# A change to a kernel

A Trainium2 kernel in raw Bass. Each change is traced through the code before it is run; then its result is given, and at the end why.

## The inputs

From the reference program:

~~~python
D_MODEL = 1024
BATCH = 1
SEQ = 512
DEPTH = 1
D_BRANCH = 512
N_BRANCHES = 3
EPS = 1e-6
GMLP_CHUNK = 128
GMLP_GROUPS = 4
GMLP_GDIM = D_BRANCH // GMLP_GROUPS
GLA_HEADS = 4
GLA_DK = D_BRANCH // 2 // GLA_HEADS
GLA_DV = D_BRANCH // GLA_HEADS
GLA_GATE_RANK = 16
GLA_GATE_TAU = 16.0
GLA_CHUNK = 64
DSA_HEADS = 4
DSA_HDIM = D_BRANCH // DSA_HEADS
DSA_IDX_HEADS = 4
DSA_IDX_DIM = 64
DSA_QBLOCK = 128
DSA_TOPK_MAX = 256
N_BUCKETS = 32
MAX_DISTANCE = 128
N_GROUPS = 4
EXPERTS_PER_GROUP = 4
N_EXPERTS = N_GROUPS * EXPERTS_PER_GROUP
D_EXPERT = 256
TOPK_IN_GROUP = 2
IN_SIZES = (
    D_BRANCH, D_BRANCH,
    GLA_HEADS * GLA_DK, GLA_HEADS * GLA_DK,
    GLA_HEADS * GLA_DV, GLA_HEADS * GLA_DV,
    GLA_GATE_RANK,
    DSA_HEADS * DSA_HDIM, DSA_HEADS * DSA_HDIM, DSA_HEADS * DSA_HDIM,
    DSA_IDX_HEADS * DSA_IDX_DIM, DSA_IDX_DIM, DSA_IDX_HEADS,
    N_BRANCHES * D_MODEL,
)
N_IN = sum(IN_SIZES)
MIX_WIDTH = D_MODEL
HEAD_DIM = 64
NSA_HEADS = 8
CONV_K = 3
def setup_inputs(seed=0):
    out = dict(first_inputs(seed))
    for name, value in second_inputs(seed + 1).items():
        if name != "x":
            out[name + "_2"] = value
    return out
def setup_inputs(seed=0):
    import zlib
    import numpy as np
    out = dict(_drawn_inputs(seed))
    spreads = {}
    factors = {'gmlp_ln_g': 5.03,
     'gmlp_ln_b': 32.152,
     'gmlp_b_s': 3.288,
     'gla_b_gate': 6.562,
     'gla_norm_g': 3.509,
     'dsa_qnorm_g': 8.0,
     'dsa_knorm_g': 8.0,
     'rel_bias': 2.714,
     'b_branch_gate': 4.902,
     'b_group': 49.258,
     'b_router': 55.357}
    for name, (base, spread) in spreads.items():
        noise = np.random.default_rng([zlib.crc32(name.encode()), seed]).standard_normal(out[name].shape)
        drawn = base * np.exp(spread * noise) if base else spread * noise
        out[name] = __import__('jax').numpy.asarray(drawn.astype(out[name].dtype))
    for name, factor in factors.items():
        out[name] = (out[name] * factor).astype(out[name].dtype)
    return out
~~~

## The kernel

This version passes the check below. Parts that the changes do not touch are left out, as marked.

~~~python
from contextlib import ExitStack
import numpy as np
import concourse.bass as bass
from concourse import mybir
from concourse.alu_op_type import AluOpType as ALU
ACT = mybir.ActivationFunctionType
F32 = mybir.dt.float32
F32R = mybir.dt.float32r
U32 = mybir.dt.uint32
I32 = mybir.dt.int32
AX = mybir.AxisListType
P = 128
# ... lines 13 to 23 left out
BANKS = 6
# ... lines 25 to 34 left out
CONST = {"ident": 128, "ones": 128, "causal": 128, "noadm": 128, "band": 128, "levels": 8 * 128, "cmpmask": ST * 32,
# ... lines 36 to 44 left out
CON, NCONST = offsets(CONST)
# ... lines 46 to 56 left out
NPIECES = sum(n for _, n in STREAM)
KIND = []
for _name, _n in STREAM:
    for _ in range(_n):
        KIND.append("mod" if _name.startswith("mod") else "split")
MOE_AT = sum(n for name, n in STREAM[:[name for name, _ in STREAM].index("moe0")])
# ... lines 63 to 82 left out
for _n, _piece in enumerate((t, j) for t in PAIR_TASKS for j in range(MOE_PIECES)):
    ORDER.append(_piece)
    for _ in range(GAPS.get(_n, 0)):
# ... lines 86 to 113 left out
def build(nc, stream, xT, memT, cols_d, rows_d, const_d, wsT, gate2_d, relT, onehot, router_d,
          cw1_d, cw2_d, peT, out):
    ctx = ExitStack()
    with ctx:
        sems = {}
        def sem(name):
            if name not in sems:
                sems[name] = ctx.enter_context(nc.semaphore("s_" + name))
            return sems[name]
        def sb(name, shape, dt=F32):
            return ctx.enter_context(nc.sbuf_tensor("b_" + name, shape, dt))
# ... lines 125 to 133 left out
        con = sb("con", [P, NCONST])
# ... lines 135 to 145 left out
        ps = ctx.enter_context(nc.psum_tensor("ps", [P, BANKS + 2, 512], F32))
# ... lines 147 to 159 left out
        ident = con[:, CON["ident"]:CON["ident"] + P]
        ones = con[:, CON["ones"]:CON["ones"] + P]
        causal = con[:, CON["causal"]:CON["causal"] + P]
        noadm = con[:, CON["noadm"]:CON["noadm"] + P]
        band = con[:, CON["band"]:CON["band"] + P]
        levelmask = tiles(con[:, CON["levels"]:CON["levels"] + LEVELS * P], LEVELS)
        cmpmask = tiles(con[:, CON["cmpmask"]:CON["cmpmask"] + ST * 32], ST)
# ... lines 167 to 183 left out
        rstds = [rstd, ar(8192, 512), ps[:, 7, :]]
        summand = ps[:, 6, :]
# ... lines 186 to 207 left out
        qs = tiles(ar(2048, 1024), 2)
# ... lines 209 to 258 left out
        def route(name, n=4):
            at_ = CON["route"] + ROUTE[name]
            return con[:, at_:at_ + n]
# ... lines 262 to 313 left out
        bank_groups = {"main": list(range(BANKS)), "out": [BANKS, BANKS + 1], "side": [], "logits": [], "turned": []}
        turn = {group: 0 for group in bank_groups}
        released_by = {}
# ... lines 317 to 350 left out
            return KD * m + (min(KD, 3 * part) if m < 12 and CONV_UNITS[m] == 3 else 4 * part)
        CONV_END = conv_over(11)
        HALVES = 4
        OUT_FROM = CONV_END + 2
        def out_half_steps_by(i):
            return max(0, 4 * HALVES * (i - OUT_FROM + 1) // (len(units2) + ULAG + 1 - OUT_FROM))
        def out_half_over(m):
            return min(i for i in range(len(units2) + ULAG + 1) if out_half_steps_by(i) >= 4 * m + 4)
        last_job = {"dsa": {job[1]: i for i, job in enumerate(jobs1)}}
        TLAG = 3
        def heads(ap):
            return ap[:, :, 0:P].rearrange("p g (j n) -> p g j n", j=4)[:, :, :, 0:NCMP]
        def acts_by(t, e):
            return sum(TASK_BLOCKS[u] for u, _ in ACTS[:ACTS.index((t, e)) + 1])
        def staged_by(t, h):
            return sum(TASK_BLOCKS[u] for u, _ in STAGES[:STAGES.index((t, h)) + 1])
        RSTDS_BY_N0 = 1 + 4 + 8 + 1
        TURNED_BEHIND = {(0, 1): (1, (0, 1)), (0, 2): (1, (2,)), (0, 3): (1, (3,)),
                         (1, 1): (2, (0,)), (1, 3): (2, (1,)), (1, 5): (2, (2,)), (1, 7): (2, (3,)),
                         (1, 10): (4, (0,)), (1, 11): (4, (1,)), (2, 1): (4, (2,)), (2, 3): (4, (3,)),
                         (2, 5): (3, (0,)), (2, 7): (3, (1,)), (2, 9): (3, (2,)), (2, 11): (3, (3,))}
        Y_BEHIND = {9: (0, 1), 10: (2, 3, 4), 11: (5, 6, 7)}
        SLOT_ORDER = [0, 1, 2, 4, 3]
        block = ctx.enter_context(nc.Block())
        @block.tensor
        def _(pe):
            def open_bank(key, frees, group="main", times=1, by=None):
                b = bank_groups[group][turn[group] % len(bank_groups[group])]
                turn[group] += 1
                if b in released_by:
                    pe.wait_ge(sem(released_by[b][0]), released_by[b][1])
                if by is None:
                    by = handed[frees] = handed.get(frees, 0) + times
                released_by[b] = frees, by
                bank_of[key] = b
                return ps[:, b, :]
            def open_pair(key, frees, group, times=1):
                b = bank_groups[group][turn[group] % len(bank_groups[group])]
                turn[group] += 1
                for one in (b, b + 1):
                    if one in released_by:
                        pe.wait_ge(sem(released_by[one][0]), released_by[one][1])
                handed[frees] = handed.get(frees, 0) + times
                for one in (b, b + 1):
                    released_by[one] = frees, handed[frees]
                bank_of[key] = b
                return ps[:, b:b + 2, :]
            def share_banks(**groups):
# ... lines 399 to 404 stand in the diff
            def weight_tile():
                if here["tile"] == PIECE:
                    here["tile"] = 0
                    here["piece"] += 1
                if here["tile"] % PART == 0:
                    split_part(here["tile"] // PART)
                n, slot = here["tile"], here["piece"] % SPLIT_SLOTS
                here["tile"] += 1
                return slot, n * P
            def piece_over(ins, *keys):
                mark(ins, *keys)
                piece_end.append(marks[0])
            def three(o, ahi_, alo_, bhi_, blo_, start, stop):
                pe.matmul(o, ahi_, bhi_, start=start, stop=False)
                pe.matmul(o, ahi_, blo_, start=False, stop=False)
                return pe.matmul(o, alo_, bhi_, start=False, stop=stop)
            def linear(key, outs, nk, hi, lo, k0, frees, split_key=None, n=S, ready=0, behind=None):
                outs = list(outs)
                if split_key and 2 * nk == PIECE:
                    here["piece"] += 1
                    slot = here["piece"] % SPLIT_SLOTS
                    o = [open_bank((key, m), frees(m) if callable(frees) else frees) for m in outs[:2]]
                    for k in range(nk):
                        if k >= ready:
                            pe.wait_ge(sem("lo"), SPLITS[split_key] + k - ready + 1)
                        for i in range(2):
                            if (i * nk + k) % PART == 0:
                                split_part((i * nk + k) // PART)
                            c = (i * nk + k) * P
                            ins = three(o[i][:, 0:n], whi[:, slot, c:c + P], wlo[:, slot, c:c + P],
                                        hi[:, k0 + k, 0:n], lo[:, k0 + k, 0:n], k == 0, k == nk - 1)
                            if k == nk - 1:
                                (piece_over if i else mark)(ins, (key, outs[i]))
                    if behind:
                        behind(outs[1])
                    outs, split_key = outs[2:], None
                for m in outs:
                    o = open_bank((key, m), frees(m) if callable(frees) else frees)
                    for k in range(nk):
                        if split_key and m == outs[0]:
                            pe.wait_ge(sem("lo"), SPLITS[split_key] + k + 1)
                        slot, c = weight_tile()
                        ins = three(o[:, 0:n], whi[:, slot, c:c + P], wlo[:, slot, c:c + P],
                                    hi[:, k0 + k, 0:n], lo[:, k0 + k, 0:n], k == 0, k == nk - 1)
                        keys = [(key, m)] if k == nk - 1 else []
                        if here["tile"] == PIECE:
                            piece_over(ins, *keys)
                        elif keys:
# ... lines 453 to 483 left out
            def norm_sum(key, n, width=S, group="main"):
                o = open_bank(key, "mean_square_read", group)
                for k in range(n):
                    pe.wait_ge(sem("squares"), len(squares) + 1)
                    ins = pe.matmul(o[:, 0:width], ones, sq[len(squares) % 2][:, 0:width],
# ... lines 489 to 491 left out
            def linear_summed(outs, tile_of, hi, lo, split_key, sum_key, ahead=None, added=False):
# ... lines 493 to 500 left out
                for k in range(KD):
                    if ahead and k + 2 < KD:
                        ahead(k + 2)
                    pe.wait_ge(sem("lo"), SPLITS[split_key] + k + 1)
                    for i, (key, _) in enumerate(outs):
                        n, t = tile_of(k, i)
                        here["piece"] = first + n
                        if t % PART == 0:
                            split_part(t // PART)
                        slot, c = (first + n) % SPLIT_SLOTS, t * P
                        ins = three(o[key], whi[:, slot, c:c + P], wlo[:, slot, c:c + P],
                                    hi[:, k, :], lo[:, k, :], k == 0, k == KD - 1)
                        used[n] = used.get(n, 0) + 1
                        keys = [key] if k == KD - 1 else []
                        if used[n] == PIECE:
                            piece_over(ins, *keys)
                        elif keys:
                            mark(ins, *keys)
                    if added:
                        continue
                    pe.wait_ge(sem("squares"), len(squares) + 1)
                    ins = pe.matmul(total, ones, sq[len(squares) % 2], start=k == 0, stop=k == KD - 1)
                    mark(ins, *([sum_key] if k == KD - 1 else []))
                    squares.append(marks[0])
                if added:
                    norm_product(sum_key, KD)
            def by_tiles(k, i):
                return i // 2, (i % 2) * KD + k
            def by_rows(k, i):
                return k // 4, (k % 4) * 4 + i
            def norm_product(key, n, group="main"):
                square_base[key] = len(squares), adds[0]
                assert len(squares) % 2 == 0 and n % 2 == 0
                adds[0] += n - 2
                o = open_bank(key, "mean_square_read", group)
                pe.wait_ge(sem("squares_added"), adds[0])
                pe.matmul(o[:, :], ones, square_at(key, 0), start=True, stop=False)
                pe.wait_ge(sem("squares"), len(squares) + n)
                mark(pe.matmul(o[:, :], ones, square_at(key, n - 1), start=False, stop=True), key)
                squares.extend([marks[0]] * n)
            def mod_products(lo_, hi_):
                for n in range(lo_, hi_):
                    pe.wait_ge(sem("mod_used"), 2 * n + 2)
                    o = open_bank(("mod", n), "mod_read")
                    for m in range(4):
                        ins = pe.matmul(o[:, m:m + 1], accmod(n)[:, m * P:(m + 1) * P], ones[:, 0:1],
                                        start=True, stop=True)
                    mark(ins, ("mod", n))
            pe.wait_ge(sem("const_in"), 16)
# ... lines 550 to 555 stand in the diff
                o = open_bank(("vec", i), "vec_read")
                mark(pe.matmul(o[0:12, 0:n], Yf[0:33, 2048:2060], Yf[0:33, 2060 + c0:2060 + c0 + n],
                               start=True, stop=True), ("vec", i))
            linear("au", range(4), KD, hhi, hlo, 0, "gelu_u")
            linear("gqk", range(2), KD, hhi, hlo, 0, "gla_qk")
            mod_products(4, 5)
            linear("gqk", range(2, 4), KD, hhi, hlo, 0, "gla_qk")
# ... lines 563 to 568 stand in the diff
            pe.wait_ge(sem("gate2_in"), 16)
            for a in range(2):
                o = open_bank(("z", a), "z_read")
                mark(pe.matmul(o[:, 0:S], g2[:, a * P:(a + 1) * P], misc[0:16, :], start=True, stop=True), ("z", a))
            o = open_bank("iw", "iw_read")
            for T in range(ST):
                ins = pe.transpose(o[:, T * P:(T + 1) * P], misc[:, T * P:(T + 1) * P], ident)
            mark(ins, "iw")
            linear_tokens("gv", 512, hhi, hlo, "gla_v")
            mod_products(8, 10)
            for g in range(4):
                if g == 0:
                    pe.wait_ge(sem("ln_done"), 4)
                    pe.wait_ge(sem("spatial_masked"), 1)
                o = open_bank(("mix", g), "mix_read")
                for c in range(ST):
                    ins = pe.matmul(o[:, c * P:(c + 1) * P], gv_[:, c, g * P:(g + 1) * P], wsm[:, g, :],
                                    start=True, stop=True)
                mark(ins, ("mix", g))
            def merge(n, hi, lo, k0, split_key, between=()):
                step = dict(between)
                for half in range(2):
                    m = 4 * half
                    for i in (0, 2):
                        linear(("gate", n), range(m + i, m + i + 2), KD, hhi, hlo, 0, "gate_read")
                        if (half, i) in step:
                            step[half, i]()
                    if half == 0:
                        pe.wait_ge(sem("lo"), SPLITS[split_key] + 4)
                    linear(("up", n), range(m, m + 4), 4, hi, lo, k0, "up_read")
                    if (half, 4) in step:
                        step[half, 4]()
            def attn_of(h, c):
                at_ = ((h % 2) * 8 + 2 * c + h // 2) * P
                return attn[:, at_:at_ + P]
            def level(lv):
                if lv < LEVELS - 1:
                    pe.wait_ge(sem("level_scaled"), 2 * (lv + 1))
                qk_q, qk_k = (qs, ksc) if lv < LEVELS - 1 else (qg, kg)
                for n in range(4):
                    o = open_bank(("level", lv, n), "level_read")
                    r = slice(64 * (n % 2), 64 * (n % 2) + 64)
                    for i in range(4):
                        cs = slice((2 * (n // 2) + i // 2) * P, (2 * (n // 2) + i // 2 + 1) * P)
                        ins = pe.matmul(o[:, i * P:(i + 1) * P], qk_k[r, i % 2, cs], qk_q[r, i % 2, cs],
                                        start=True, stop=True)
                    mark(ins, ("level", lv, n))
            merge(0, ahi, alo, 0, "ya", {(0, 4): lambda: level(0), (1, 0): lambda: level(1), (1, 2): lambda: level(2),
# ... lines 617 to 620 left out
            share_banks(main=[6, 7, 0, 1, 2, 3, 4, 5])
# ... lines 622 to 629 left out
            share_banks(main=[4, 5, 6, 7, 0, 1, 2])
# ... lines 631 to 640 left out
            share_banks(main=[0, 1, 2, 4])
            pe.wait_ge(sem("state"), 3)
            pe.wait_ge(sem("level_read"), 4 * LEVELS)
            for h in range(4):
                r = slice(64 * (h % 2), 64 * (h % 2) + 64)
                o = open_bank(("og", h), "og_read")
                for c in range(ST):
# ... lines 648 to 650 left out
                    if c:
                        ins = pe.matmul(o[:, cs], state[r, c - 1, (h // 2) * P:(h // 2 + 1) * P],
                                        qs[r, h // 2, cs], start=False, stop=True)
# ... lines 654 to 660 left out
            share_banks(side=[0, 1, 2, 4])
            index_products(1)
            share_banks(main=[5])
            linear("dk", [0], KD, hhi, hlo, 0, "dk_read")
            share_banks(main=[6, 7])
            mod_products(10, 12)
            share_banks(main=[3, 6])
# ... lines 668 to 670 left out
            share_banks(main=[7, 6, 3])
# ... lines 672 to 675 left out
            share_banks(main=[0, 1, 2, 4, 6, 3])
# ... lines 677 to 679 left out
            share_banks(main=[5, 0, 1, 2, 3, 4], side=[])
            share_banks(side=[6, 7])
            def qk_norms(h):
                norm_sum(("sum_dq", h), 1, group="side")
                norm_sum(("sum_dk", h), 1, group="side")
            merge(1, ahi, alo, 4, "yb", {(0, 0): lambda: qk_norms(0), (0, 2): lambda: qk_norms(1),
                                         (0, 4): lambda: qk_norms(2), (1, 0): lambda: qk_norms(3)})
            def attention(jobs, name, logits, values, out_key, out_open):
                outs = {}
                for i in range(len(jobs) + TLAG + 1):
                    if i < len(jobs):
                        o = open_bank((name, i), name + "_logits_read")
                        mark(logits(o, jobs[i]), (name, i))
# ... lines 693 to 709 left out
            def pair_attention(units, name, logits, values, beside=None):
                frees, times = ("mem_exp", 2) if name == "mem" else (name + "_logits_read", 1)
                for i in range(len(units) + ULAG + 1):
                    if i < len(units):
                        o = open_pair((name, i), frees, "logits", times)
                        mark(logits(o, units[i]), (name, i))
# ... lines 716 to 718 left out
                    if 0 <= n < len(units):
                        kind, T, _, nt, w = units[n]
                        pe.wait_ge(sem(name + "_probs"), n + 1)
                        o = open_pair((name + "T", n), name + "_probsT", "turned")
# ... lines 723 to 729 left out
                    if n >= 0:
# ... lines 731 to 737 left out
                        ins = values(ps[:, bank_of[key], :], units[n], probsT[name][n % len(probsT[name])])
                        mark(ins, key, (name + "V", n))
            def dsa_logits(o, job):
                _, T, h, nt, w = job
                return pe.matmul(o[:, 0:w], dq[:, h, T * P:(T + 1) * P], dk[:, h, 0:w], start=True, stop=True)
            def dsa_values(o, job, pt):
                _, T, h, nt, w = job
# ... lines 745 to 756 left out
            share_banks(main=[0, 1, 2], side=[3], rows=[4, 5, 6, 7])
            pe.wait_ge(sem("mod_read"), 12)
            o = open_bank("router_shift", "router_read", "side")
            for k in range(KD):
                ins = pe.matmul(o[:, 0:20], mod[:, 24 + k:25 + k].to_broadcast([P, P]), router[:, k, :],
                                start=k == 0, stop=k == KD - 1)
            mark(ins, "router_shift")
            def routed(k):
                if k == 0:
                    open_bank("router", "router_read", "side")
                o = ps[:, bank_of["router"], :]
# ... lines 768 to 773 left out
            def h2_turned(T, half, group):
                o = open_bank(("h2_tok", T, half), "h2_tok", group)
# ... lines 776 to 778 left out
            def routed_behind(m):
                for i in {1: (), 2: (0,), 3: (1, 2)}.get(m, (m - 1,)):
                    routed(i)
            linear("wout", range(KD), KD, hhi, hlo, 0, "wout_read", "merged", behind=routed_behind)
            square_base["sum_h2"] = len(squares), adds[0]
            adds[0] += KD - 2
            o = open_bank("sum_h2", "mean_square_read")
            pe.wait_ge(sem("squares_added"), adds[0])
            for T in range(ST):
                pe.matmul(o[:, T:T + 1], sq[0][:, T * P:(T + 1) * P], ones[:, 0:1], start=T == 0, stop=False)
            h2_turned(0, 0, "rows")
            pe.wait_ge(sem("squares"), len(squares) + KD)
            for T in range(ST):
                ins = pe.matmul(o[:, T:T + 1], square_at("sum_h2", KD - 1)[:, T * P:(T + 1) * P], ones[:, 0:1],
                                start=False, stop=T == ST - 1)
            mark(ins, "sum_h2")
            squares.extend([marks[0]] * KD)
            routed(KD - 1)
            h2_turned(0, 1, "rows")
            h2_turned(1, 0, "rows")
            share_banks(side=[2, 3])
            pe.wait_ge(sem("grouped"), 1)
            o = open_bank("counts", "counts_read", "side")
            mark(pe.matmul(o[:, 0:16], ones_r, goh_r, start=True, stop=True), "counts")
            h2_turned(1, 1, "rows")
            o = open_bank("places", "places_read", "side")
            pe.matmul(o[:, 0:16], causal_r, goh_r, start=True, stop=False)
            for T in range(ST - 1):
                ins = pe.matmul(tiles(o[:, 4 * T + 4:16], ST - 1 - T), ones_r,
                                tiles(goh_r, ST)[:, T, :].unsqueeze(1).to_broadcast([P, ST - 1 - T, 4]),
                                start=False, stop=T == ST - 2)
            mark(ins, "places")
            for T, half in ((2, 0), (2, 1), (3, 0), (3, 1)):
                h2_turned(T, half, "rows")
            def slots_filled(key, blocks, times):
                o = open_bank(key, "slots_known", "side")
                for T in range(ST):
                    pe.wait_ge(sem("in_slot"), times + T + 1)
                    for b in blocks:
                        ins = pe.matmul(o[:, 2 * b:2 * b + 2], in_slot[:, T, b * P:(b + 1) * P], token_r[:, T, :],
                                        start=b == blocks[0] and T == 0, stop=b == blocks[-1] and T == ST - 1)
                mark(ins, key)
            slots_filled("slots0", range(2), 0)
            slots_filled("slots1", range(2, SLOT_BLOCKS), ST)
            share_banks(main=[0, 1, 2, 3], turned=[4, 5, 6, 7])
            def next_piece():
                here["piece"] += 1
                return here["piece"] % SPLIT_SLOTS
# ... lines 827 to 832 stand in the diff
                else:
                    pe.wait_ge(sem("rows_gathered"), 16 * (SLOT_BLOCKS - TASK_SLOT[2]))
                for q in qs:
                    o = open_bank(("slot_h", t, q), "slot_lo", "turned", 2)
                    for k in (2 * q, 2 * q + 1):
                        for b in blocks:
                            c = (k % 2) * 2 * P + b * P
                            ins = pe.transpose(o[:, c:c + P], slot_rows[TASK_SLOT[t] + b][:, k * P:(k + 1) * P], ident)
                    mark(ins, ("slot_h", t, q))
            def act_turned(t, e):
                nb = TASK_BLOCKS[t]
                pe.wait_ge(sem("slot_act"), acts_by(t, e))
                o = open_bank(("act", t, e), "act_lo", "turned")
                for i in range(2):
                    for b in range(nb):
                        ins = pe.transpose(o[:, (i * nb + b) * P:(i * nb + b + 1) * P],
                                           act_of(t, e)[:, b, i * P:(i + 1) * P], ident)
                mark(ins, ("act", t, e))
            def y_turned(d):
                pe.wait_ge(sem("single_gathered"), 16 * (1 + ST))
                o = open_bank(("y", d), "spread_added", "side")
                for T in range(ST):
                    ins = pe.transpose(o[:, T * P:(T + 1) * P], y_tok[:, T, d * P:(d + 1) * P], ident)
                mark(ins, ("y", d))
            def spread_tile(d):
                blocks = range(TASK_BLOCKS[LAST])
                pe.wait_ge(sem("token_of"), TASK_BLOCKS[LAST])
                pe.wait_ge(sem("out_lo"), TASK_BLOCKS[LAST] * (d // 4 + 1))
                o = open_bank(("spread", d), "spread_added", "side")
                for b in blocks:
                    token_of = ahi[:, 0:4, token_cols(b)]
                    pe.matmul(o, hhi[:, d, slot_cols(LAST, b)], token_of, start=b == 0, stop=False)
                    ins = pe.matmul(o, hlo[:, d, slot_cols(LAST, b)], token_of, start=False, stop=b == blocks[-1])
                mark(ins, ("spread", d))
            def gate_up(t, j):
                blocks = range(TASK_BLOCKS[t])
                e, half = divmod(j, 2)
                slot = next_piece()
                if half == 0:
                    for b in blocks:
                        open_bank(("slot_gu", t, e, b), "slot_act", by=acts_by(t, e) - blocks[-1] + b)
                for n in range(PARTS):
                    k = 4 * half + n
                    split_part(n)
                    if e == 0:
                        pe.wait_ge(sem("slot_lo"), KD * SLOT_ORDER.index(t) + k + 1)
                    for b in blocks:
                        ins = three(ps[:, bank_of["slot_gu", t, e, b], :], hhi[:, k, slot_cols(t, b)], hlo[:, k, slot_cols(t, b)],
# ... lines 881 to 885 left out
            def down_rows(t, j):
# ... lines 887 to 895 left out
                for m in range(PARTS):
# ... lines 897 to 899 left out
                    for b in blocks:
                        ins = three(ps[:, bank_of["slot_out", t, h, b], :], ahi[:, f, slot_cols(t, b)], alo[:, f, slot_cols(t, b)],
# ... lines 902 to 912 left out
            share_banks(turned=[4, 5], side=[6, 7])
# ... lines 914 to 925 left out
            share_banks(main=[0, 1, 2, 3, 4], side=[5, 6, 7])
# ... lines 927 to 938 left out
            share_banks(main=[0, 1, 2, 3, 4, 5], side=[])
# ... lines 940 to 942 left out
            for i, src in enumerate((kc_pad, vc_pad)):
                o = tiles(open_bank(("hid", i), "chid")[:, 0:2 * (NCMP + 2)], 2)
                pe.matmul(o, ident, zeros[:, 0:1].unsqueeze(1).to_broadcast([P, 2, NCMP + 2]), start=True, stop=False)
# ... lines 946 to 971 left out
            def out_half_step(m, k):
# ... lines 973 to 977 left out
                ins = three(ps[:, bank_of["out_half", m], :], whi[:, slot, c:c + P], wlo[:, slot, c:c + P],
# ... lines 979 to 984 left out
            share_banks(main=[0, 1, 2, 3, 4, 5], side=[7])
# ... lines 986 to 1037 left out
            share_banks(logits=[0, 2], turned=[4], out=[6])
            pair_attention(units2, "nsa", nsa_logits, nsa_values, conv_beside)
            share_banks(main=[0, 1, 2, 3, 5, 6, 7, 4], side=[4])
            def wout2_half(ms, k0, split_key=None):
                for m in ms:
                    if k0 == 0 or m < HALVES:
                        open_bank(("wout2", m), "wout2_read", by=m + 1)
                    for k in range(k0, k0 + 4):
                        if split_key and m == ms[0]:
                            pe.wait_ge(sem("lo"), SPLITS[split_key] + k - k0 + 1)
                        slot, c = weight_tile()
                        ins = three(ps[:, bank_of["wout2", m], :], whi[:, slot, c:c + P], wlo[:, slot, c:c + P],
                                    ahi[:, k, :], alo[:, k, :], k == (4 if m < HALVES else 0), k == KD - 1)
                    keys = [("wout2", m)] if k == KD - 1 else []
                    if here["tile"] == PIECE:
                        piece_over(ins, *keys)
                    elif keys:
                        mark(ins, *keys)
            def mem_sums():
                o = open_bank("sum_mem", "mean_square_read", "side")
                adds[0] += 2
                pe.wait_ge(sem("squares_added"), adds[0])
                halves_ = mem_sq[:, 0:MEM], mem_sq[:, MEM:2 * MEM]
                for n in range(2):
                    pe.matmul(o[:, 0:MEM], ones, halves_[n], start=n == 0, stop=False)
                for T in range(2):
                    for n in range(2):
                        ins = pe.matmul(o[:, MEM + T:MEM + T + 1], halves_[n][:, T * P:(T + 1) * P], ones[:, 0:1],
                                        start=False, stop=T == 1 and n == 1)
                mark(ins, "sum_mem")
                squares.extend([marks[0]] * 2)
            norm_product("sum_conv", 4, "side")
            wout2_half([4], 0)
            norm_product("sum_nsa", 4, "side")
            wout2_half([5, 6, 7], 0)
            wout2_half([0, 1, 2, 3], 4, "nsa")
            share_banks(side=[5])
            mem_sums()
            wout2_half([4, 5, 6, 7], 4)
            share_banks(main=[0, 1, 2, 3, 4, 5])
            pe.wait_ge(sem("lo"), SPLITS["mem"] + KD)
            linear("memk", [0], KD, hhi, hlo, 0, "memk_read", n=MEM)
            norm_product("sum_w2", KD)
            adds[0] += 1
            linear("memk", [1], KD, hhi, hlo, 0, "memk_read", n=MEM)
            linear_tokens("memv", 256, hhi, hlo, "memv_read", nt=2)
            linear_summed([(("memq", m), "memq_read") for m in range(2)], by_tiles, ahi, alo, "n2", "sum_n2")
            def mem_logits(o, unit):
                _, T, a, nt, w = unit
                for g in range(2):
                    ins = pe.matmul(o[:, g, 0:w], mq[half(g), a, T * P:(T + 1) * P], mk[half(g), a, :],
                                    start=True, stop=True)
                return ins
            def mem_values(o, unit, pt):
                _, T, a, nt, w = unit
                for j in range(nt):
                    for g in range(2):
                        c = 64 * (2 * a + g)
# ... lines 1096 to 1110 stand in the diff
            def x_turned(i):
                half, T = divmod(i, ST)
                o = open_bank(("x_tok", i), "x_tok")
                for k in range(4):
                    ins = pe.transpose(o[:, k * P:(k + 1) * P], X[:, 4 * half + k, T * P:(T + 1) * P], ident)
                mark(ins, ("x_tok", i))
            def down(g, nt):
                first, total, waited = here["piece"] + 1, 2 * nt * 4, set()
                for half in range(2):
                    o = [open_bank((("fd", g), half * ST + T), "fd_read") for T in range(ST)]
                    rows_at = {}
                    for k in range(nt):
                        rows_at.setdefault((half * nt + k) * 4 // PIECE, []).append(k)
                    for piece, ks in rows_at.items():
                        here["piece"] = first + piece
                        slot = here["piece"] % SPLIT_SLOTS
                        for T in range(ST):
                            for k in ks:
                                t = (half * nt + k) * 4 % PIECE
                                if T == 0:
                                    split_part(t // PART)
                                    if half == 0:
                                        pe.wait_ge(sem("lo"), SPLITS[f"ffn{g}"] + k + 1)
                                ts = slice(T * P, (T + 1) * P)
                                ins = three(o[T], ahi[:, k, ts], alo[:, k, ts],
                                            whi[:, slot, t * P:t * P + 512], wlo[:, slot, t * P:t * P + 512],
                                            k == 0, k == nt - 1)
                            keys = [(("fd", g), half * ST + T)] if k == nt - 1 else []
                            if T == ST - 1 and t + 4 == PIECE:
                                piece_over(ins, *keys)
                            elif keys:
                                mark(ins, *keys)
            for m in range(0, FFN_TILES[0], 2):
                if m:
                    linear(("fg", 0), range(m, m + 2), KD, hhi, hlo, 0, "fg_read")
                    linear(("fu", 0), range(m, m + 2), KD, hhi, hlo, 0, "fu_read")
                x_turned(m)
                x_turned(m + 1)
            down(0, FFN_TILES[0])
            for g, nt in ((1, FFN_TILES[1]), (2, FFN_TILES[2])):
                for m in range(0, nt, 2):
                    linear(("fg", g), range(m, m + 2), KD, hhi, hlo, 0, "fg_read")
                    linear(("fu", g), range(m, m + 2), KD, hhi, hlo, 0, "fu_read")
                down(g, nt)
            assert here["piece"] + 1 == KIND.count("split") == len(piece_end), (here, KIND.count("split"), len(piece_end))
        def bank(key, w=512):
            return ps[:, bank_of[key], 0:w]
# ... lines 1158 to 1167 left out
        def _(act):
# ... lines 1169 to 1251 left out
            for i, (c0, n) in enumerate(((0, REV), (REV, 512), (REV + 512, 512))):
                evacuate(("vec", i), vecs[:, c0:c0 + n], "vec_read", src=ps[0:12, bank_of[("vec", i)], 0:n])
# ... lines 1254 to 1294 left out
            run(nc.scalar.activation(edec, edec, ACT.Ln, bias=ones[:, 0:1]), "softplus")
# ... lines 1296 to 1367 left out
            def attention(jobs, name, out_of):
                log_exp_table()
                for i in range(len(jobs) + TLAG + 2):
                    if 0 <= i - TLAG < len(jobs):
# ... lines 1372 to 1376 left out
                        evacuate((name + "T", n), ring[n % len(ring)][:, 0:nt * P], name + "_probsT",
                                 src=ps[:, bank_of[(name + "T", n)], 0:nt * P])
# ... lines 1379 to 1388 left out
            def pair_attention(units, name, out_of, after=None):
                log_exp_table()
                for i in range(len(units) + ULAG + 1):
                    n = i - ULAG
                    if 0 <= n < len(units):
                        kind, T, _, nt, w = units[n]
# ... lines 1395 to 1399 left out
                        evacuate((name + "T", n), ring[n % len(ring)][0:rows_, :, 0:nt * P], name + "_probsT",
                                 src=ps[0:rows_, b:b + 2, 0:nt * P])
                    if i < len(units):
                        kind, T, _, nt, w = units[i]
# ... lines 1404 to 1409 left out
                        else:
                            act.wait_ge(sem(name + "_max"), maxima_by(units, i))
                            for g in range(2):
                                src = ps[:, b + g, 0:w] if kind == "mem" else pb[:, g, 0:w]
# ... lines 1414 to 1461 left out
            def slot_hi(t, qs=range(4)):
                nb = TASK_BLOCKS[t]
                for k in (2 * q + i for q in qs for i in range(2)):
# ... lines 1465 to 1559 left out
            for i in range(2):
                finished(act, ("hid", i))
                hid = tiles(ps[:, bank_of[("hid", i)], 0:2 * (NCMP + 2)], 2)
# ... lines 1563 to 1570 left out
            evacuate("vcmp", vcmp, "vcmp_read", src=ps[0:NCMP, bank_of["vcmp"], 0:128])
# ... lines 1572 to 1602 left out
            for k in range(HALVES):
                act.wait_ge(sem("wout2_read"), k + 1)
                square_for("sum_w2", k, Y[:, k, :])
                if k == 1:
                    finished(act, "sum_mem")
                    sums = ps[:, bank_of["sum_mem"], MEM:MEM + 2]
# ... lines 1609 to 1620 left out
            for k in range(KD):
                hi_of("n2", k, ahi[:, k, :], src=X[:, k, :], ready=("res1", k + 1), gain=col("norms", 16 + k))
                squares_of(1, lambda _: X[:, k, :])
                if k == 2:
                    for T in range(2):
                        evacuate(("memv", T), mv_[:, T, :], "memv_read", w=MEM, scale=mem_rstd[:, T:T + 1])
# ... lines 1627 to 1669 left out
        def _(dve):
# ... lines 1671 to 1714 left out
            for i, (name, n) in enumerate(STREAM):
                first[name] = sum(x for _, x in STREAM[:i])
# ... lines 1717 to 1746 left out
            run(V.tensor_tensor(wsm, wsm, causal.unsqueeze(1).to_broadcast([P, 4, P]), ALU.mult), "spatial_masked")
# ... lines 1748 to 1779 left out
            def mixed(g, dst):
                finished(dve, ("mix", g))
                dve.wait_ge(sem("gelu_u"), 4)
                b_ = rows[:, ROW["b_s"] + g * P:ROW["b_s"] + (g + 1) * P].unsqueeze(1).to_broadcast([P, ST, P])
# ... lines 1784 to 1789 left out
            for n in range(8):
                c_ = slice(n * P, (n + 1) * P)
                run(V.tensor_tensor_scan(bcum[:, c_], ones, edec[:, c_], 0.0, ALU.mult, ALU.add), wait=n == 7)
# ... lines 1793 to 1803 left out
            def difference(lv):
                half = 1 << lv
                b_ = bcum.rearrange("p (n b) -> p n b", b=2 * half)
                ref = b_[:, :, half - 1:half].to_broadcast([P, 1024 // (2 * half), 2 * half])
# ... lines 1808 to 1817 left out
            for lv in range(LEVELS):
                if lv < LEVELS - 1:
# ... lines 1820 to 1823 left out
                    run(V.tensor_tensor(halves(flat(qs), lv, 1), halves(flat(qg), lv, 1), halves(edec, lv, 1), ALU.mult),
# ... lines 1825 to 1829 left out
                if lv == LEVELS - 1:
                    dve.wait_ge(sem("decay"), LEVELS)
                    run(V.tensor_tensor(flat(qs), flat(qg), edec, ALU.mult))
                    b_ = bcum.rearrange("p (n b) -> p n b", b=P)
                    run(V.tensor_tensor(edec.rearrange("p (n b) -> p n b", b=P), b_[:, :, P - 1:P].to_broadcast([P, 8, P]), b_,
# ... lines 1835 to 1837 left out
                for n in range(4):
# ... lines 1839 to 1841 left out
                    if 2 <= lv < LEVELS - 1:
                        nb = P >> (lv + 1)
                        mask = halves(mask, lv, 1).unsqueeze(1).to_broadcast([P, 4, nb, 1 << lv])
                        dst, new = (halves(t, lv, 1).rearrange("p (h n) b -> p h n b", h=4) for t in (dst, new))
                    else:
                        mask = mask.unsqueeze(1).to_broadcast([P, 4, P])
# ... lines 1848 to 1899 left out
            def select(T):
# ... lines 1901 to 1907 left out
                run(V.tensor_tensor_scan(cu, ones[:, 0:1].to_broadcast([P, w]), eq_, 0.0, ALU.mult, ALU.add))
# ... lines 1909 to 1962 left out
            def dsa_bias(job, o, pb):
                _, T, h, nt, w = job
# ... lines 1965 to 1986 left out
            for k in range(KD):
# ... lines 1988 to 1992 left out
                if k == 1:
                    run(V.tensor_tensor_scan(count_up, ones[:, 0:1].to_broadcast([P, SLOTS]),
                                             ones[:, 0:1].to_broadcast([P, SLOTS]), 0.0, ALU.mult, ALU.add))
                    run(V.tensor_copy(token_r, route("token").unsqueeze(2).to_broadcast([P, ST, 2])))
                    run(V.tensor_copy(ones_r, ones))
# ... lines 1998 to 2003 left out
            bias_ = scol[:, 0:20].unsqueeze(1).to_broadcast([P, ST, 20])
            run(V.tensor_tensor(lg, tiles(bank("router", 128), ST)[:, :, 0:20],
                                tok_rstd.unsqueeze(2).to_broadcast([P, ST, 20]), ALU.mult), "router_read")
            run(V.tensor_tensor(lg, lg, bias_, ALU.add))
            r1 = small[:, 448:452].unsqueeze(2)
            r2 = small[:, 452:456].unsqueeze(2)
# ... lines 2010 to 2012 left out
            run(V.tensor_tensor(t16, lg[:, :, 0:4], r1.to_broadcast([P, ST, 4]), ALU.is_equal))
            run(V.tensor_tensor(t16, t16, route("first").unsqueeze(1).to_broadcast([P, ST, 4]), ALU.mult))
            run(V.tensor_reduce(small[:, 452:456], t16, AX.X, ALU.max))
            run(V.tensor_tensor(tiles(goh_r, ST), t16, r2.to_broadcast([P, ST, 4]), ALU.is_equal), "grouped")
            run(V.tensor_tensor(goh, t16, r2.to_broadcast([P, ST, 4]), ALU.is_equal))
            run(V.tensor_tensor(gl_e, lg[:, :, 0:4], r1.to_broadcast([P, ST, 4]), ALU.subtract), "route_max")
# ... lines 2019 to 2022 left out
            def across(t, n=4):
                return t.unsqueeze(1).to_broadcast([P, n, 4])
            def down(t, n=4):
                return t.unsqueeze(2).to_broadcast([P, n, 4])
            def of_group(g):
                dst = sel if g == 0 else t16
                run(V.tensor_tensor(dst, lg[:, :, 4 + 4 * g:8 + 4 * g], goh[:, :, g:g + 1].to_broadcast([P, ST, 4]),
# ... lines 2030 to 2039 left out
            run(V.tensor_tensor(scol[:, 53:55], most.to_broadcast([P, 2]), route("bounds", 2), ALU.is_gt))
# ... lines 2041 to 2043 left out
            run(V.tensor_tensor(picked, ranked16.unsqueeze(1).to_broadcast([P, 3, 4, 4]),
                                by_rank.unsqueeze(2).to_broadcast([P, 3, 4, 4]), ALU.mult))
# ... lines 2046 to 2062 left out
            def first_of(dst, src, best):
                run(V.tensor_tensor(dst, src, best.to_broadcast([P, ST, 4]), ALU.is_equal))
                run(V.tensor_tensor(dst, dst, route("first").unsqueeze(1).to_broadcast([P, ST, 4]), ALU.mult))
                run(V.tensor_reduce(small[:, 460:464], dst, AX.X, ALU.max))
                run(V.tensor_tensor(dst, dst, small[:, 460:464].unsqueeze(2).to_broadcast([P, ST, 4]), ALU.is_equal))
# ... lines 2068 to 2089 left out
            def weighed():
# ... lines 2091 to 2099 left out
                run(V.tensor_tensor(e1, e1, w1_.unsqueeze(2).to_broadcast([P, ST, 4]), ALU.mult))
                run(V.tensor_tensor(e2, e2, dif.unsqueeze(2).to_broadcast([P, ST, 4]), ALU.mult))
                run(V.tensor_tensor(e1, e1, e2, ALU.add), "combined")
            def slot_lo(t, qs=range(4)):
                nb = TASK_BLOCKS[t]
                cols_ = slice(TASK_COL[t], TASK_COL[t] + nb * P)
                for k in (2 * q + i for q in qs for i in range(2)):
# ... lines 2107 to 2194 left out
            for pad in (kc_pad, vc_pad):
                for at_, half_ in ((0, 0), (16 + S, PIECE // 2)):
                    run(V.tensor_copy(pad[:, :, at_:at_ + 16:2],
                                      pe_s[:, half_:half_ + PIECE // 2].unsqueeze(1).to_broadcast([P, 2, PIECE // 2])), "pads")
# ... lines 2199 to 2237 left out
            def nsa_bias(unit, lg, pb):
# ... lines 2239 to 2244 left out
                elif far:
                    run(V.tensor_tensor(pb[:, :, 0:far], lg[:, :, 0:far],
                                        near[:, :, 0:1].to_broadcast([P, 2, far]), ALU.add), "step", False)
# ... lines 2248 to 2257 left out
            def pair_attention(units, name, bias_of=None, gate_of=None, after=None):
# ... lines 2259 to 2262 left out
                def spread(t):
                    return per_head(t).unsqueeze(3).to_broadcast(eight)
                for i in range(len(units) + 1):
                    if i < len(units):
                        kind, T, _, nt, w = units[i]
# ... lines 2268 to 2272 left out
                        lg = ps[:, b:b + 2, :]
# ... lines 2274 to 2282 left out
                    if i:
                        n = i - 1
                        kind1, T1, _, nt1, w1 = units[n]
                        st1, pb1 = ustat[:, n % 4, :], ring[n % len(ring)]
                        dve.wait_ge(sem(name + "_exp"), exps_by(units, n))
                        if kind1 == "cmp":
                            pv = heads(pb1)
                            mask = cmpmask[:, T1, 0:NCMP].unsqueeze(1).unsqueeze(1).to_broadcast(eight)
# ... lines 2291 to 2354 left out
            for m in range(2):
                finished(dve, ("memk", m))
                run(V.tensor_tensor(mk[:, m, :], bank(("memk", m), MEM), rstd[:, 0:MEM], ALU.mult), "memk_read")
# ... lines 2358 to 2429 left out
        def _(pool):
# ... lines 2431 to 2495 left out
        def _(sp):
# ... lines 2497 to 2505 left out
            for i, kind in enumerate(KIND):
                if i == RAW_SLOTS:
                    sp.dma_start(con[:, 0:2 * P], const_d[:, 0:2 * P]).then_inc(sem("const_in"), 16)
# ... lines 2509 to 2512 left out
                if i == 3 * RAW_SLOTS + 2:
                    sp.dma_start(Yf[0:33, 2048:2060], relT).then_inc(sem("tables_in"), 16)
                    sp.dma_start(Yf[0:33, 2060:2060 + VEC], onehot).then_inc(sem("tables_in"), 16)
                    sp.dma_start(con[:, 2 * P:], const_d[:, 2 * P:]).then_inc(sem("masks_in"), 16)
# ... lines 2517 to 2563 left out
def constants():
# ... lines 2565 to 2569 left out
    put("ones", np.ones((P, P)))
# ... lines 2571 to 2599 left out
def layout(x):
# ... lines 2601 to 2654 left out
    all_tiles = np.concatenate([t for name, _ in STREAM for t in parts[name]], 0)
# ... lines 2656 to 2698 left out
~~~

## The check

Each version is built for the chip and then run in the instruction-level simulator with its race detector on. The run must end, and the outputs must be finite and agree with the reference within bounds. A version can fail by a data race, a semaphore race, a deadlock, NaN or inf, wrong values, a read of memory that it has not written, or a refusal by the build. The simulator fills memory that was never written with NaN and refuses most reads of bytes that still belong to an earlier tile.

## Change 1, to the kernel above

~~~diff
--- before.py
+++ after.py
@@ -399,6 +399,12 @@
                 bank_groups.update(groups)
                 for group in groups:
                     turn[group] = 0
+            def awake(n, group="main"):
+                b = bank_groups[group][turn[group] % len(bank_groups[group])]
+                if b in released_by:
+                    pe.wait_ge(sem(released_by[b][0]), released_by[b][1])
+                for _ in range(n):
+                    pe.matmul(ps[:, b, :], ones, con[:, 0:512], start=True, stop=True)
             def split_part(part):
                 name, n = SPLIT_BY[here["piece"]][part]
                 pe.wait_ge(sem(name), n)
@@ -550,6 +556,7 @@
             mod_products(0, 2)
             norm_sum("sum_h1", KD)
             mod_products(2, 4)
+            awake(7)
             linear_tokens("av", 512, hhi, hlo, "gelu_v", "h1")
             pe.wait_ge(sem("tables_in"), 16 * 2)
             for i, (c0, n) in enumerate(((0, REV), (REV, 512), (REV + 512, 512))):
@@ -563,6 +570,7 @@
             mod_products(5, 6)
             linear("misc", range(2), KD, hhi, hlo, 0, "misc_read")
             mod_products(6, 7)
+            awake(5)
             linear("misc", range(2, 4), KD, hhi, hlo, 0, "misc_read")
             mod_products(7, 8)
             pe.wait_ge(sem("misc_read"), 4)
@@ -827,6 +835,8 @@
             def slots_turned(t, qs=range(4)):
                 blocks = range(TASK_BLOCKS[t])
                 if t == 0:
+                    if 0 in qs:
+                        awake(11, "turned")
                     pe.wait_ge(sem("first_gathered"), 16 * TASK_BLOCKS[0])
                 elif t == 1:
                     pe.wait_ge(sem("single_gathered"), 16)
@@ -1096,15 +1106,17 @@
                         ins = pe.matmul(o[half(g), a * P:(a + 1) * P], mv_[:, j, c:c + 64], pt[:, g, j * P:(j + 1) * P],
                                         start=j == 0, stop=j == nt - 1)
                 return ins
+            share_banks(logits=[0, 2], turned=[4], out=[6, 7])
+            pe.wait_ge(sem("memv_read"), 2)
+            awake(6, "turned")
+            pe.wait_ge(sem("memk_read"), 2)
             pe.wait_ge(sem("memq_read"), 2)
-            pe.wait_ge(sem("memk_read"), 2)
-            pe.wait_ge(sem("memv_read"), 2)
-            share_banks(logits=[0, 2], turned=[4], out=[6, 7])
             pair_attention(units3, "mem", mem_logits, mem_values)
             share_banks(main=[0, 1, 2, 3, 4, 5])
             pe.wait_ge(sem("lo"), SPLITS["mo"] + ST)
             linear("memo", range(KD), 2, ahi, alo, 0, "memo_read")
             norm_product("sum_mo", KD)
+            awake(9)
             linear_summed([((("fg", 0), 0), "fg_read"), ((("fg", 0), 1), "fg_read"),
                            ((("fu", 0), 0), "fu_read"), ((("fu", 0), 1), "fu_read")], by_tiles, hhi, hlo, "n4", "sum_n4",
                           added=True)
~~~

### Trace

1. The hunks in order.
 - New `awake(n, group)`: picks the group's next bank without advancing `turn`, waits on `released_by[b]`, and issues n fp32 matmuls with stationary `ones`, moving `con[:, 0:512]`, output `ps[:, b, :]`.
 - `awake(7)` on main, after `mod_products(2, 4)` and before `linear_tokens("av", ...)` and the `tables_in` wait.
 - `awake(5)` on main, between `mod_products(6, 7)` and `linear("misc", range(2, 4), ...)`.
 - `awake(11, "turned")` in `slots_turned(0)`, before the `first_gathered` wait.
 - Mem section: `share_banks` moves above three waits, which are reordered, with `awake(6, "turned")` between them.
 - `awake(9)` on main, after `norm_product("sum_mo", KD)`.

2. Shape and legality. `ones` is [128,128] and `con[:, 0:512]` is [128,512], both fp32 in SBUF. The output is 512 fp32, which is 2048 bytes, one bank; the Trainium skill's PSUM page allows 512 output columns per matmul. Every call has `start=True`, so nothing is accumulated onto old data. No semaphore is incremented, so every count elsewhere stays as it was.

3. Is the bank free when awake writes it? `awake` uses the same index as the next `open_bank` of that group and waits on the same `released_by[b]` pair, so the previous reader is done. The next owner repeats that satisfied wait and starts its group with a clearing matmul. Both writers are on TensorE, whose matmuls start and complete in program order according to the Trainium skill. For `awake(9)`: main was reset to six banks, memo takes 8 and the sum takes 1, so turn is 9 and the bank is index 3. Its release is on `memo_read`, which `linear_summed` would have waited for next anyway. That leaves the banks sound.

4. Who writes `con[:, 0:512]`? `CONST` starts ident 128, ones 128, causal 128, noadm 128, so the range covers columns 0 to 511. The SP queue loads it in two pieces. At `i == RAW_SLOTS`: `sp.dma_start(con[:, 0:2 * P], ...).then_inc(sem("const_in"), 16)`, columns 0 to 255. At `i == 3 * RAW_SLOTS + 2`: `sp.dma_start(con[:, 2 * P:], const_d[:, 2 * P:]).then_inc(sem("masks_in"), 16)`, columns 256 onward. The moving operand therefore needs both loads.

5. Has TensorE waited for the second load at `awake(7)`? Its printed waits up to there are `const_in` 16, `mod_used` up to 2*3+2 = 8 and `squares` up to 8. None names `masks_in`. The `tables_in` wait of 32 comes after `awake(7)`, and even that concerns the two DMAs issued ahead of the mask load on the same queue. The Trainium skill's DMA page says two DMAs through the same engine are not ordered in completion and that the ordering an author has is the completion semaphore.

6. Could the order arrive transitively? `mod_used` and `squares` report work on the first mod pieces and on the input to be normalised, which needs neither causal nor noadm. The printed user of causal is the `wsm` product ending in `"spatial_masked"`, and TensorE waits for that only at the `("mix", 0)` step, long after. Some early waits of the other engines are left out, but none of the work printed before this point depends on the mask load. So the DMA write of columns 256 to 511 and the seven reads of them are unordered.

7. What would the read bring? If the load has not landed, columns 256 to 511 are unwritten and hold NaN. The next owner overwrites its columns with `start=True`, so any junk there would probably never reach an output. The conflict of access itself remains, and a race detector reports it whatever the values.

8. Remaining places. `awake(5)` comes after the tables wait but still before `spatial_masked`. `awake(11, "turned")` and the later calls come after the `spatial_masked` wait, by which time the masks must have been used. In the mem section, all three waits still precede `pair_attention`; `memv_read`, `memk_read` and `memq_read` are incremented by other engines from matmuls already issued, so the reorder adds no cycle. `share_banks` is build-time only.

9. Weighing. Banks, counts and waits elsewhere hold. The first fault met is `awake(7)` reading `con[:, 256:512]` against the `masks_in` DMA with no wait between. The read of unwritten NaN depends on timing; the missing order does not. The forecast is a data race in SBUF.

Verdict before the run: it fails with a data race (chance of passing: 6 in 100).

### Result

The version read memory that it had not written, or went out of bounds.

~~~text
RuntimeError: Attempt to read data for sbuf tensor b_con (id: 15) accessed memory that's partially uninitialized
~~~

## Trying a fix

Steps 4 to 7 found it: `b_con` (id 15) is `con`, partially uninitialized because columns 256 to 511 await `masks_in` when `awake(7)` reads `con[:, 0:512]`. A repair must read only the `const_in` columns; reading columns 0 to 255 twice inside `awake` mends every call.

~~~diff
--- before.py
+++ after.py
@@ -405,5 +405,6 @@
                     pe.wait_ge(sem(released_by[b][0]), released_by[b][1])
                 for _ in range(n):
-                    pe.matmul(ps[:, b, :], ones, con[:, 0:512], start=True, stop=True)
+                    pe.matmul(tiles(ps[:, b, :], 2), ones, con[:, 0:2 * P].unsqueeze(1).to_broadcast([P, 2, 2 * P]),
+                              start=True, stop=True)
             def split_part(part):
                 name, n = SPLIT_BY[here["piece"]][part]
~~~

The moving operand now names only columns that the `const_in` wait of 16 covers, still 512 per matmul into one bank. No wait, count or space changes. The broadcast over a middle dimension has a printed precedent in the `places` matmul. What remains is a fault hidden later, such as a bank conflict at `awake(11, "turned")` or in the mem section; the release waits speak against it. Chance of passing: 84 in 100.

The patched version passed the check.

The run confirms that the patch cures the fault; it was not run on a chip. "A repair must read only the `const_in` columns" is too strong: a `masks_in` wait before `awake(7)` would also order the read, provided that the SP queue can reach that load while TensorE stands at the wait, which depends on stream lines left out. The patch adds no wait and keeps every call and 512 moving columns. It gives up only the mask values as filler. No call was tested alone.

## Why change 1 failed

The rule, from the check, is that a version can fail by a read of memory that it has not written, as here by a matmul's moving operand. Before the change, the printed tensor lines up to `awake(7)` used only `ones` from `con`; `causal` first reached TensorE, in the printed lines, through `wsm`, behind `spatial_masked`.

On a chip the seven products could be computed from stale or half-landed bytes. Each uses `start=True`, and the next owner starts the bank over, so the junk appears to be discarded.

The trace in hindsight. Steps 4 to 6 found the right bytes and the missing wait; the class was wrong. Step 7 saw that the columns would be unwritten "If the load has not landed", but treated that as a side effect. Step 9 then ranked the missing order first, as independent of timing, and assumed without checking that the race report would come before the read check.

The code left the other outcome open. The mask load is issued only at `if i == 3 * RAW_SLOTS + 2`, behind the stream's earlier pieces and after the two `tables_in` DMAs, whereas `awake(7)` stands even before the wait on `tables_in`. An early read of unwritten bytes was therefore possible, and a read check stops at it. The value of `RAW_SLOTS` is left out, so the printed lines do not time the load; the message shows that the read came first.

Step 8 leaned on `spatial_masked` for the later calls. It shows that causal had landed, and noadm arrives in the same DMA, so that conclusion holds.

To carry over. When an added read spans a buffer filled by several DMAs, match each column range to its own completion semaphore, waited on directly or through work that waited on it, and where a load without such an order is issued late in its queue, allow for an unwritten read being reported before a race.
